# A change to a kernel

A Trainium2 kernel in Tile. Each change is traced through the code before it is run; then its result is given, and at the end why.

## The inputs

From the reference program:

~~~python
D_MODEL = 1024
BATCH = 1
SEQ = 256
DEPTH = 2
CHUNK = 64
Q_BLOCK = 128
MEM_LEN = 256
A_HEADS = 8
A_HEAD_DIM = 64
A_LEFT_CHUNKS = 8
A_BAND = (A_LEFT_CHUNKS + 1) * CHUNK
A_REL_MIN = -(CHUNK - 1)
A_REL_MAX = 256
A_REL_SIZE = A_REL_MAX - A_REL_MIN + 1
B_HEADS = 8
B_Q_LORA = 384
B_KV_LORA = 256
B_NOPE = 64
B_ROPE = 32
B_V = 64
ROPE_BASE = 10000.0
C_HEADS = 8
C_HEAD_DIM = 64
N_BRANCHES = 3
BRANCH_WIDTH = 512
A_COLS = 3 * A_HEADS * A_HEAD_DIM
B_COLS = B_Q_LORA + B_KV_LORA + B_ROPE
C_COLS = 3 * C_HEADS * C_HEAD_DIM
GATE_COLS = N_BRANCHES * D_MODEL
IN_COLS = A_COLS + B_COLS + C_COLS + C_HEADS + GATE_COLS
XA_HEADS = 4
XA_HEAD_DIM = 128
FFN_HIDDEN = ((8 * D_MODEL // 3 + 255) // 256) * 256
LN_EPS = 1e-5
RMS_EPS = 1e-6
kernel_name = "hybrid_chunk_causal_gated_encoder"
~~~

The reference program's inputs, by name, type and shape:

~~~text
x: float32 [1, 256, 1024]
mem: float32 [1, 256, 1024]
positions: int32 [1, 256]
ln_mix_g: float32 [2, 1024]
ln_mix_b: float32 [2, 1024]
w_in: float32 [2, 1024, 6824]
b_gate: float32 [2, 3, 1024]
b_forget: float32 [2, 8]
a_rel_bias: float32 [2, 8, 320]
b_q_norm: float32 [2, 384]
b_kv_norm: float32 [2, 256]
b_w_uq: float32 [2, 384, 768]
b_w_ukv: float32 [2, 256, 1024]
w_branch: float32 [2, 3, 512, 1024]
w_mix_out: float32 [2, 1024, 1024]
ln_xa_g: float32 [2, 1024]
ln_xa_b: float32 [2, 1024]
xa_w_q: float32 [2, 1024, 512]
xa_w_kv: float32 [2, 1024, 1024]
xa_w_o: float32 [2, 512, 1024]
ln_ffn_g: float32 [2, 1024]
ln_ffn_b: float32 [2, 1024]
ffn_w_gu: float32 [2, 1024, 5632]
ffn_w_down: float32 [2, 2816, 1024]
~~~

## The kernel

This version passes the check below. Parts that the changes do not touch are left out, as marked.

~~~python
import math
from contextlib import ExitStack
import concourse.bass as bass
import concourse.tile as tile
from concourse import mybir
from concourse.masks import make_identity
from concourse._compat import with_exitstack
F32 = mybir.dt.float32
F32R = mybir.dt.float32r
I32 = mybir.dt.int32
AF = mybir.ActivationFunctionType
ALU = mybir.AluOpType
AX = mybir.AxisListType
P = 128
L = 2
D = 1024
T = 256
KT = D // P
H = 8
DH = 64
REL = 320
QL = 384
KVL = 256
NOPE = 64
ROPE = 32
QD = NOPE + ROPE
XH = 4
FF = 2816
FT = FF // P
MAGIC = 12582912.0
NEG = -1.0e30
PRIO = 400
ALPHA = (2 * L) ** 0.25
LN_EPS = 1e-5
RMS_EPS = 1e-6
C_A = 0
C_CQ = 1536
C_CKV = C_CQ + QL
C_KR = C_CKV + KVL
C_C = C_KR + ROPE
C_F = C_C + 1536
C_G = C_F + H
class Chunks:
    def __init__(self, nc, raw_pool, split_pool, slot_pool, ahead_load, ahead_split):
        self.nc, self.raw_pool, self.split_pool, self.slot_pool = nc, raw_pool, split_pool, slot_pool
        self.plan, self.raw, self.parts = [], {}, {}
        self.loaded = self.split = self.used = 0
        self.ahead_load, self.ahead_split = ahead_load, ahead_split
    def add(self, kts, cols, pieces, slots=None):
        self.plan.append((kts, cols, pieces, slots))
    def _load(self, i):
        kts, cols, pieces, _ = self.plan[i]
        t = self.raw_pool.tile([P, kts, cols], F32, tag="raw", name=f"raw{i}")
        at = 0
        for src in pieces:
            w = src.shape[1]
            src = src.rearrange("(k p) n -> p k n", p=P)
            for k in range(0, kts, 2 if i < 2 else kts):
                e = k + (2 if i < 2 else kts)
                self.nc.sync.dma_start(t[:, k:e, at : at + w], src[:, k:e, :])
            at += w
        self.raw[i] = t
    def _split(self, i):
        kts, cols, _, slots = self.plan[i]
        raw = self.raw.pop(i)
        pool, tags = (self.split_pool, ("hi", "lo")) if slots is None else (self.slot_pool, slots)
        hi = pool.tile([P, kts, cols], F32R, tag=tags[0], name=f"hi{i}")
        lo = pool.tile([P, kts, cols], F32R, tag=tags[1], name=f"lo{i}")
        for h in range(2):
            c = (slice(None), slice(None), slice(h * cols // 2, (h + 1) * cols // 2))
            if kts % 2 == 0:
                c = (slice(None), slice(h * kts // 2, (h + 1) * kts // 2))
            self.nc.scalar.copy(hi[c], raw[c])
            self.nc.vector.tensor_tensor(
                out=lo[c], in0=raw[c], in1=hi[c].bitcast(F32), op=ALU.subtract
            )
        self.parts[i] = (hi, lo)
    def prefetch(self):
        n = len(self.plan)
        while self.loaded < min(n, self.used + self.ahead_load):
            self._load(self.loaded)
            self.loaded += 1
        while self.split < min(n, self.used + self.ahead_split, self.loaded):
            self._split(self.split)
            self.split += 1
    def next(self):
        i = self.used
        self.used += 1
        self.prefetch()
        while self.split <= i:
            if self.loaded <= self.split:
                self._load(self.loaded)
                self.loaded += 1
            self._split(self.split)
            self.split += 1
        return self.parts.pop(i)
@with_exitstack
def encoder_kernel(
# ... lines 99 to 103 left out
):
    nc = tc.nc
    mm = nc.tensor.matmul
    pool = lambda name, bufs, **kw: ctx.enter_context(tc.tile_pool(name=name, bufs=bufs, **kw))
    const = pool("const", 1)
    resid = pool("resid", 1)
    big = pool("big", 1)
    tmp = pool("tmp", 3)
    vals = pool("vals", 2)
    med = pool("med", 2)
    bcast = pool("bcast", 1)
    probs = pool("probs", 3)
    small = pool("small", 4)
    gate = pool("gate", 2)
    rawp = pool("rawp", 3)
    splitp = pool("splitp", 3)
    dram = pool("dram", 2, space=bass.MemoryType.DRAM)
    ps_mm = pool("ps_mm", 4, space=bass.MemoryType.PSUM)
    ps_at = pool("ps_at", 4, space=bass.MemoryType.PSUM)
    def bank(name):
        return ps_mm.tile([P, 512], F32, tag="mm", name=name)
    def abank(name):
        return ps_at.tile([P, 512], F32, tag="at", name=name)
    def bigtile(slot, name, dt=F32):
        return big.tile([P, 8, T], dt, tag=f"s{slot}", name=name)
    W = Chunks(nc, rawp, splitp, big, 5, 2)
# ... lines 130 to 170 left out
    for t in range(2):
        xt = resid.tile([P, D], F32, tag=f"x{t}", name=f"x{t}")
        for h in range(2):
            c = slice(512 * h, 512 * (h + 1))
            nc.sync.dma_start(xt[:, c], x_in[0, t * P : (t + 1) * P, c])
        x.append(xt)
        if t == 0:
            ident = const.tile([P, P], F32, tag="ident", name="ident")
            make_identity(nc, ident)
            W.ahead_load = 1
            W.prefetch()
    W.ahead_load = 5
    W.prefetch()
    nhalf = const.tile([P, 2], F32, tag="nhalf", name="nhalf")
    nc.gpsimd.memset(nhalf, -0.5)
    mask_b = const.tile([P, 384], F32, tag="mask_b", name="mask_b")
    nc.gpsimd.memset(mask_b, 0.0)
    nc.gpsimd.memset(mask_b[0:64, 64:128], NEG)
    nc.gpsimd.memset(mask_b[0:64, 320:384], NEG)
    tri = const.tile([P, T], F32, tag="tri", name="tri")
    nc.gpsimd.memset(tri, 1.0)
# ... lines 192 to 195 left out
    cc = const.tile([P, 2, ROPE], F32, tag="cc", name="cc")
    ss = const.tile([P, 2, ROPE], F32, tag="ss", name="ss")
    def rotary_tables():
        half = ROPE // 2
        pos_i = const.tile([P, 2], I32, tag="pos_i", name="pos_i")
        nc.sync.dma_start(pos_i, positions)
        pos = const.tile([P, 2], F32, tag="pos", name="pos")
        nc.vector.tensor_copy(pos, pos_i)
        freq = const.tile([P, half], F32, tag="freq", name="freq")
        for i in range(half):
            nc.gpsimd.memset(freq[:, i : i + 1], 10000.0 ** (-i / half))
        halfpi = const.tile([P, 1], F32, tag="halfpi", name="halfpi")
        nc.gpsimd.memset(halfpi, math.pi / 2)
        ang = const.tile([P, 2, half], F32, tag="ang", name="ang")
        for t in range(2):
            nc.vector.tensor_scalar(
                out=ang[:, t], in0=freq, scalar1=pos[:, t : t + 1], scalar2=None, op0=ALU.mult
            )
        n = const.tile([P, 2, half], F32, tag="turn", name="turn")
        nh = const.tile([P, 2, half], F32, tag="turn_h", name="turn_h")
        nc.vector.tensor_scalar(
            out=n, in0=ang, scalar1=1.0 / (2 * math.pi), scalar2=MAGIC, op0=ALU.mult, op1=ALU.add
        )
        nc.vector.tensor_scalar(out=n, in0=n, scalar1=MAGIC, scalar2=None, op0=ALU.subtract)
        nc.vector.tensor_scalar(
            out=nh, in0=n, scalar1=1.0 / 4096, scalar2=MAGIC, op0=ALU.mult, op1=ALU.add
        )
        nc.vector.tensor_scalar(
            out=nh, in0=nh, scalar1=MAGIC, scalar2=4096.0, op0=ALU.subtract, op1=ALU.mult
        )
        nc.vector.tensor_tensor(out=n, in0=n, in1=nh, op=ALU.subtract)
        c1 = 6.28125
        c2 = round((2 * math.pi - c1) * 2**20) / 2**20
        c3 = 2 * math.pi - c1 - c2
        for c in (c1, c2, c3):
            for part in (nh, n):
                nc.vector.scalar_tensor_tensor(
                    out=ang, in0=part, scalar=-c, in1=ang, op0=ALU.mult, op1=ALU.add
                )
        lim = 3.1415925
        nc.vector.tensor_scalar(
            out=ang, in0=ang, scalar1=lim, scalar2=-lim, op0=ALU.min, op1=ALU.max
        )
        nc.scalar.activation(ss[:, :, half:], ang, AF.Sin)
        nc.vector.scalar_tensor_tensor(
            out=n, in0=ang, scalar=-1.0, in1=ang, op0=ALU.mult, op1=ALU.max
        )
        nc.scalar.activation(cc[:, :, 0:half], n, AF.Sin, bias=halfpi, scale=-1.0)
        nc.vector.tensor_copy(cc[:, :, half:], cc[:, :, 0:half])
        nc.vector.tensor_scalar(
            out=ss[:, :, 0:half], in0=ss[:, :, half:], scalar1=-1.0, scalar2=None, op0=ALU.mult
        )
    xTh = const.tile([P, KT, T], F32R, tag="xTh", name="xTh")
    xTl = const.tile([P, KT, T], F32R, tag="xTl", name="xTl")
    def split_out(hi, lo, ps):
        nc.scalar.copy(hi, ps)
        nc.vector.tensor_tensor(out=lo, in0=ps, in1=hi.bitcast(F32), op=ALU.subtract)
    def transpose_in(src, hi, lo, t, name):
        with tc.high_priority(PRIO):
            transpose_in_(src, hi, lo, t, name)
    def transpose_in_(src, hi, lo, t, name):
        for g in range(2):
            ps = abank(f"{name}_t{t}{g}")
            for k in range(4):
                nc.tensor.transpose(
                    ps[:, k * P : (k + 1) * P], src[:, (4 * g + k) * P : (4 * g + k + 1) * P], ident
                )
            split_out(
                hi[:, 4 * g : 4 * g + 4, t * P : (t + 1) * P],
                lo[:, 4 * g : 4 * g + 4, t * P : (t + 1) * P],
                ps.rearrange("p (k q) -> p k q", k=4),
            )
    def ws(ps, w, m, k0, act, kts, start=True, stop=True):
        hi, lo = w
        ah, al = act
        for k in range(kts):
            c = slice(m * P, (m + 1) * P)
            mm(ps, hi[:, k, c], ah[:, k0 + k, :], start=start and k == 0, stop=False)
            mm(ps, hi[:, k, c], al[:, k0 + k, :], start=False, stop=False)
            mm(ps, lo[:, k, c], ah[:, k0 + k, :], start=False, stop=stop and k == kts - 1)
    def as_(ps, w, c, k0, act, t, kts, start=True, stop=True):
        hi, lo = w
        ah, al = act
        s = slice(t * P, (t + 1) * P)
        for k in range(kts):
            mm(ps, ah[:, k0 + k, s], hi[:, k, c], start=start and k == 0, stop=False)
            mm(ps, ah[:, k0 + k, s], lo[:, k, c], start=False, stop=False)
            mm(ps, al[:, k0 + k, s], hi[:, k, c], start=False, stop=stop and k == kts - 1)
    def rstd(dst, src, scale, eps):
        nc.gpsimd.tensor_scalar(
            out=dst, in0=src, scalar1=scale, scalar2=eps, op0=ALU.mult, op1=ALU.add
        )
        nc.gpsimd.tensor_tensor(out=dst, in0=dst, in1=nhalf[:, 0 : dst.shape[1]], op=ALU.pow)
    def load_gains(g, b, name):
        gt = med.tile([P, D], F32, tag="med", name=f"{name}_g")
        bt = med.tile([P, D], F32, tag="med", name=f"{name}_b")
        nc.sync.dma_start(gt, g.partition_broadcast(P))
        nc.sync.dma_start(bt, b.partition_broadcast(P))
        return gt, bt
    def norm_residual(t, ps, gb, name, last=False):
        with tc.high_priority(PRIO):
            norm_residual_(t, ps, gb, name, last)
    def norm_residual_(t, ps, gb, name, last):
        g, b = gb
        xt = x[t]
        st = small.tile([P, 2, 6], F32, tag="st", name=f"{name}_st{t}")
# ... lines 302 to 307 left out
        mv = small.tile([P, 2], F32, tag="mv", name=f"{name}_mv{t}")
        nc.vector.bn_aggr(mv, st.rearrange("p a b -> p (a b)"))
        r = small.tile([P, 1], F32, tag="r", name=f"{name}_r{t}")
# ... lines 311 to 324 left out
    xT = (xTh, xTl)
    def softmax_head(name, s, bias0, bias1, scale):
        p = probs.tile([P, 512], F32, tag="p", name=f"{name}_p")
        nm = small.tile([P, 2], F32, tag="nm", name=f"{name}_nm")
        sm = small.tile([P, 2], F32, tag="sm", name=f"{name}_sm")
        for i, (c, bias) in enumerate(((slice(0, 128), bias0), (slice(128, 384), bias1))):
            nc.vector.tensor_tensor_reduce(
                out=p[:, c], in0=s[:, c], in1=bias, scale=-scale, scalar=3.0e38,
                op0=ALU.add, op1=ALU.min, accum_out=nm[:, i : i + 1],
            )
            nc.scalar.activation(
                p[:, c], p[:, c], AF.Exp, bias=nm[:, i : i + 1], scale=-1.0,
                accum_out=sm[:, i : i + 1],
            )
        nc.vector.reciprocal(sm, sm)
        for i, c in enumerate((slice(0, 128), slice(128, 384))):
            nc.vector.tensor_scalar(
                out=p[:, c], in0=p[:, c], scalar1=sm[:, i : i + 1], scalar2=None, op0=ALU.mult
            )
        return p
    class Heads:
        def __init__(self, name, q, k, v, bias, scale, y):
            self.name, self.q, self.k, self.v, self.bias = name, q, k, v, bias
            self.scale, self.y, self.h, self.o, self.p = scale, y, 0, None, None
        def step(self):
            h = self.h
            if h > H:
                return False
            self.h += 1
            nm = f"{self.name}{h}"
            pt = None
            if h > 0:
                ps = abank(f"{nm}_ptps")
                for i in range(3):
                    c = slice(i * P, (i + 1) * P)
                    nc.tensor.transpose(ps[:, c], self.p[:, c], ident)
                pt = probs.tile([P, 512], F32, tag="pt", name=f"{nm}_pt", bufs=2)
                nc.vector.tensor_copy(pt[:, 0:384], ps[:, 0:384])
            if h < H:
                q, k = self.q(h), self.k(h)
                s = abank(f"{nm}_s")
                mm(s[:, 0:128], q[:, 0:128], k[:, 0:128], start=True, stop=True)
                mm(s[:, 128:384], q[:, 128:256], k, start=True, stop=True)
                b0, b1 = self.bias(h)
                self.p = softmax_head(nm, s, b0, b1, self.scale)
            if h > 0:
                h -= 1
                if h % 2 == 0:
                    self.o = abank(f"{nm}_o")
                rows = slice(64 * (h % 2), 64 * (h % 2) + 64)
                c = slice(h * DH, (h + 1) * DH)
                mm(self.o[rows, 0:256], self.v[0][:, c], pt[:, 0:256], start=True, stop=False)
                mm(self.o[rows, 128:256], self.v[1][:, c], pt[:, 256:384], start=False, stop=True)
                if h % 2 == 1:
                    split_out(self.y[:, h // 2, :], self.y[:, 4 + h // 2, :], self.o[:, 0:256])
            return True
    pending = []
    def heads(n):
        while n and pending:
            if pending[0].step():
                n -= 1
            else:
                pending.pop(0)
    def flush(hd):
        while hd.h <= H:
            heads(1)
    def mixer(l, finish):
        name = f"l{l}"
        qg = bcast.tile([P, QL + KVL], F32, tag="qg", name=name + "qg")
        nc.sync.dma_start(qg[:, 0:QL], b_q_norm[l].partition_broadcast(P))
        nc.sync.dma_start(qg[:, QL:], b_kv_norm[l].partition_broadcast(P))
        bf = bcast.tile([P, H], F32, tag="bf", name=name + "bf")
        nc.sync.dma_start(bf, b_forget[l].partition_broadcast(P))
        hb = bcast.tile([P, 24], F32, tag="hb", name=name + "hb")
        nc.sync.dma_start(hb, b_gate[l])
        nc.vector.tensor_scalar(out=hb, in0=hb, scalar1=0.5, scalar2=None, op0=ALU.mult)
        rel = bigtile(1, name + "rel")
        nc.gpsimd.memset(rel[0:64, :, 0:64], NEG)
# ... lines 403 to 427 left out
        cns, kpe, logf = [], [], small.tile([P, 2, H], F32, tag="logf", name=name + "logf")
        z = small.tile([P, 2, H], F32, tag="z", name=name + "z")
        e = small.tile([P, 2, H], F32, tag="e", name=name + "e")
        for t in range(2):
            cn = tmp.tile([P, 768], F32, tag="tmp", name=f"{name}cn{t}")
            sq = small.tile([P, 2], F32, tag="sq", name=f"{name}sq{t}")
            rs = small.tile([P, 2], F32, tag="rs", name=f"{name}rs{t}")
# ... lines 435 to 443 left out
            kp = small.tile([P, ROPE], F32, tag="kp", name=f"{name}kp{t}")
            kq = small.tile([P, ROPE], F32, tag="kq", name=f"{name}kq{t}")
# ... lines 446 to 457 left out
        nc.scalar.activation(e, e, AF.Ln, bias=1.0)
# ... lines 459 to 475 left out
        fq = small.tile([P, 2, H], F32, tag="fq", name=name + "fq")
        fk = bigtile(4, name + "fk")
        def forget_sums():
            fq_ps = abank(name + "fq")
            mm(fq_ps[:, 0:8], tri[:, 0:128], logf[:, 0, :], start=True, stop=True)
            mm(fq_ps[:, 8:16], tri[:, 128:256], logf[:, 0, :], start=True, stop=False)
            mm(fq_ps[:, 8:16], tri[:, 0:128], logf[:, 1, :], start=False, stop=True)
            nc.vector.tensor_copy(fq.rearrange("p a b -> p (a b)"), fq_ps[:, 0:16])
            fr_ps = abank(name + "fr")
            mm(fr_ps[0:8, 0:256], logf[:, 0, :], tri, start=True, stop=False)
            mm(fr_ps[0:8, 128:256], logf[:, 1, :], tri[:, 0:128], start=False, stop=True)
            fr = gate.tile([H, T], F32, tag="fb", name=name + "fr")
            nc.vector.tensor_scalar(
                out=fr, in0=fr_ps[0:8, 0:256], scalar1=-1.0, scalar2=None, op0=ALU.mult
            )
            fd = dram.tile([H, T], F32, tag="fd", name=name + "fd")
            nc.sync.dma_start(fd, fr)
            nc.sync.dma_start(
                fk.rearrange("p a b -> p (a b)"), fd.rearrange("a b -> (a b)").partition_broadcast(P)
            )
        def qk_pairs(dst, tag):
            for c in range(4):
                w = W.next()
                ps = bank(f"{name}{tag}{c}")
                for m in range(2):
                    ws(ps[:, m * T : (m + 1) * T], w, m, 0, xT, 8)
                nc.scalar.mul(
                    dst[:, 2 * c : 2 * c + 2, :], ps.rearrange("p (m q) -> p m q", m=2),
                    DH**-0.5 if c < 2 else 1.0,
                )
                yield
        def values(tag):
            w0, w1 = W.next(), W.next()
            v = vals.tile([P, 2, 512], F32, tag="v", name=f"{name}{tag}")
            for t in range(2):
                ps = bank(f"{name}{tag}{t}")
                as_(ps, w0, slice(0, 512), 0, xT, t, 4, True, False)
                as_(ps, w1, slice(0, 512), 4, xT, t, 4, False, True)
                nc.scalar.copy(v[:, t, :], ps)
            return [v[:, 0, :], v[:, 1, :]]
        qka = bigtile(0, name + "qka")
        for c, _ in enumerate(qk_pairs(qka, "a")):
            if c == 3:
                latents_in()
        va = values("va")
        ya, yb, yc = (bigtile(i, name + "y" + s, F32R) for i, s in ((7, "a"), (8, "b"), (3, "c")))
        def pair(t, off):
            return lambda h: t[64 * (h % 2) : 64 * (h % 2) + 64, off + h // 2, :]
        ha = Heads(
            name + "a", pair(qka, 0), pair(qka, 4), va,
            lambda h: (rel[:, h, 127::-1], rel[:, h, ::-1]), 1.0, ya,
        )
        pending.append(ha)
        heads(1)
        forget_sums()
        def heads_in(src, dst, tag):
            for hp in range(4):
                ps = abank(f"{name}{tag}bT{hp}")
                for i in range(2):
                    for t in range(2):
                        nc.tensor.transpose(
                            ps[0:QD, (2 * i + t) * P : (2 * i + t + 1) * P],
                            src[t][:, 2 * hp + i, :], ident,
                        )
                nc.scalar.copy(
                    dst[0:QD, 2 * hp : 2 * hp + 2, :], ps[0:QD].rearrange("p (m q) -> p m q", m=2)
                )
        qb, kb = bigtile(5, name + "qb"), bigtile(6, name + "kb")
        qtok = [tmp.tile([P, H, QD], F32, tag="tmp", name=f"{name}qt{t}") for t in range(2)]
        for c in range(2):
            w = W.next()
            for t in range(2):
# ... lines 548 to 552 left out
                ra = small.tile([P, 4, ROPE], F32, tag="ra", name=f"{name}ra{c}{t}", bufs=2)
                rb = small.tile([P, 4, ROPE], F32, tag="rb", name=f"{name}rb{c}{t}", bufs=2)
                bc = lambda z: z.unsqueeze(1).broadcast_to([P, 4, z.shape[1]])
                nc.vector.tensor_tensor(
                    out=ra, in0=v[:, :, NOPE:QD], in1=bc(cc[:, t]), op=ALU.mult
                )
                nc.vector.tensor_tensor(
                    out=rb[:, :, 0:16], in0=v[:, :, NOPE + 16 : QD], in1=bc(ss[:, t, 0:16]), op=ALU.mult
                )
                nc.vector.tensor_tensor(
                    out=rb[:, :, 16:32], in0=v[:, :, NOPE : NOPE + 16], in1=bc(ss[:, t, 16:32]), op=ALU.mult
                )
                nc.vector.tensor_tensor(out=qtok[t][:, hs, NOPE:QD], in0=ra, in1=rb, op=ALU.add)
            heads(1)
        w = W.next()
        vb = vals.tile([P, 2, 512], F32, tag="v", name=f"{name}vb")
        ktok = [tmp.tile([P, H, QD], F32, tag="tmp", name=f"{name}kt{t}") for t in range(2)]
        for t in range(2):
            for c in range(2):
                ps = bank(f"{name}ukv{c}{t}")
                as_(ps, w, slice(512 * c, 512 * (c + 1)), 0, (cTh[:, 3:5], cTl[:, 3:5]), t, 2)
                v = ps.rearrange("p (h d) -> p h d", h=4)
                hs = slice(4 * c, 4 * c + 4)
                nc.scalar.copy(ktok[t][:, hs, 0:NOPE], v[:, :, 0:NOPE])
                nc.vector.tensor_copy(
                    vb[:, t, 256 * c : 256 * (c + 1)].rearrange("p (h d) -> p h d", h=4),
                    v[:, :, NOPE:128],
                )
            nc.gpsimd.tensor_copy(
                ktok[t][:, :, NOPE:QD], kpe[t].unsqueeze(1).broadcast_to([P, H, ROPE])
            )
        heads_in(qtok, qb, "q")
        heads(1)
        qkc = bigtile(2, name + "qkc")
        for c, _ in enumerate(qk_pairs(qkc, "c")):
            heads(1)
            if c == 0:
                heads_in(ktok, kb, "k")
        flush(ha)
        vc = values("vc")
        def forget_bias(h):
            fb = gate.tile([P, 512], F32, tag="fb", name=f"{name}fb{h}")
            nc.gpsimd.tensor_scalar(
                out=fb[:, 0:128], in0=fk[:, h, 0:128], scalar1=fq[:, 0, h : h + 1], scalar2=None,
                op0=ALU.add,
            )
            nc.gpsimd.tensor_scalar(
                out=fb[:, 128:384], in0=fk[:, h, :], scalar1=fq[:, 1, h : h + 1], scalar2=None,
                op0=ALU.add,
            )
            diag = fb.rearrange("p (a b) -> p a b", a=2)[:, :, 0:128]
            nc.gpsimd.affine_select(
                out=diag, in_=diag, pattern=[[0, 2], [-1, 128]], compare_op=ALU.is_ge,
                fill=NEG, base=0, channel_multiplier=1,
            )
            return fb[:, 0:128], fb[:, 128:384]
        hbr = Heads(
            name + "b", lambda h: qb[0:QD, h, :], lambda h: kb[0:QD, h, :], [vb[:, 0, :], vb[:, 1, :]],
            lambda h: (mask_b[:, 0:128], mask_b[:, 128:384]), QD**-0.5, yb,
        )
        hc = Heads(name + "c", pair(qkc, 0), pair(qkc, 4), vc, forget_bias, 1.0, yc)
        pending.extend([hbr, hc])
        acc = bigtile(0, name + "acc")
        mh, ml = bigtile(5, name + "mh", F32R), bigtile(6, name + "ml", F32R)
        for n, (hd, y) in enumerate(((ha, ya), (hbr, yb), (hc, yc))):
            flush(hd)
            for c in range(4):
                if n == 2 and c == 1:
                    memory_in(l)
                w = W.next()
                gps = bank(f"{name}g{n}{c}")
                for m in range(2):
                    ws(gps[:, m * T : (m + 1) * T], w, m, 0, xT, 8)
                    if m == 0:
                        heads(1)
                th = gate.tile([P, 2, T], F32, tag="th", name=f"{name}th{n}{c}")
                for m in range(2):
                    col = n * 8 + 2 * c + m
                    nc.scalar.activation(
                        th[:, m, :], gps[:, m * T : (m + 1) * T], AF.Tanh,
                        bias=hb[:, col : col + 1], scale=0.5,
                    )
                if c % 2 == 0:
                    wb = W.next()
                pps = bank(f"{name}p{n}{c}")
                for m in range(2):
                    ws(pps[:, m * T : (m + 1) * T], wb, 2 * (c % 2) + m, 0, (y[:, 0:4], y[:, 4:8]), 4)
                    if m == 0:
                        heads(1)
                v = pps.rearrange("p (m q) -> p m q", m=2)
                a = acc[:, 2 * c : 2 * c + 2, :]
                dst = a if n == 0 else th
                nc.vector.scalar_tensor_tensor(
                    out=dst, in0=th, scalar=1.0, in1=v, op0=ALU.add, op1=ALU.mult
# ... lines 647 to 657 left out
        return out_proj(4, (mh, ml), 2, gb, name + "mix")
    def out_proj(chunks, act, kts, gb, name, last=False, tail=2, inside=False):
        ps = [[bank(f"{name}o{t}{h}") for h in range(2)] for t in range(2)]
        def part(w, i, t, h):
            a = act(i) if callable(act) else (act[0][:, kts * i :], act[1][:, kts * i :])
            as_(
                ps[t][h], w, slice(512 * h, 512 * (h + 1)), 0, a, t, kts,
                i == 0, i == chunks - 1,
            )
        def finish(t):
            if not last:
                transpose_in(x[t], xTh, xTl, t, name)
        for i in range(chunks - tail):
            w = W.next()
            for t in range(2):
                for h in range(2):
                    part(w, i, t, h)
        rest = [W.next() for _ in range(tail)]
        for t in range(2):
            for h in range(2):
                for j, w in enumerate(rest):
                    if inside and (t, h, j) == (1, 1, tail - 1):
                        finish(0)
                    part(w, chunks - tail + j, t, h)
            norm_residual(t, ps[t], gb, name, last)
        return finish
    memory = {}
    def memory_in(l):
        name = f"x{l}"
        memh, meml = bigtile(1, name + "memh", F32R), bigtile(8, name + "meml", F32R)
        mt = big.tile([P, 2, D], F32, tag="s4", name=name + "mem")
        nc.sync.dma_start(mt, mem[0].rearrange("(t p) d -> p t d", p=P))
        for t in range(2):
            transpose_in(mt[:, t], memh, meml, t, name + "m")
        memory[l] = (memh, meml)
    def cross(l, finish):
        name = f"x{l}"
        gb = load_gains(ln_xa_g[l], ln_xa_b[l], name)
        memT = memory[l]
        qk = bigtile(2, name + "qk")
        def project(i, act, scale, after=()):
            for c in range(2):
                w = W.next()
                ps = bank(f"{name}qk{i}{c}")
                for m in range(2):
                    ws(ps[:, m * T : (m + 1) * T], w, m, 0, act, 8)
                    if (c, m) in after:
                        after[c, m]()
                nc.scalar.mul(
                    qk[:, 4 * i + 2 * c : 4 * i + 2 * c + 2, :],
                    ps.rearrange("p (m q) -> p m q", m=2), scale,
                )
        project(1, memT, 1.0, {(0, 1): lambda: finish(0), (1, 0): lambda: finish(1)})
        project(0, xT, P**-0.5)
        p = bigtile(7, name + "p")
        for h in range(XH):
            s = abank(f"{name}s{h}")
            for t in range(2):
                mm(
                    s[:, t * T : (t + 1) * T], qk[:, h, t * P : (t + 1) * P], qk[:, 4 + h, :],
                    start=True, stop=True,
                )
            nm = small.tile([P, 2], F32, tag="nm", name=f"{name}nm{h}")
            sm = small.tile([P, 2], F32, tag="sm", name=f"{name}sm{h}")
            nc.vector.tensor_reduce(
                out=nm, in_=s.rearrange("p (t k) -> p t k", t=2), axis=AX.X, op=ALU.max, negate=True
            )
            for t in range(2):
# ... lines 726 to 730 left out
            for t in range(2):
                nc.vector.tensor_scalar(
                    out=p[:, 2 * h + t, :], in0=p[:, 2 * h + t, :], scalar1=sm[:, t : t + 1],
                    scalar2=None, op0=ALU.mult,
                )
        pt = bigtile(0, name + "pt").rearrange("p (t a) (b q) -> p t (a b) q", t=2, q=P)
        o = bigtile(3, name + "o", F32R)
        def probs_in(t):
            for hp in range(2):
                ps = abank(f"{name}pp{t}{hp}")
                for i in range(2):
                    for k in range(2):
                        nc.tensor.transpose(
                            ps[:, (2 * i + k) * P : (2 * i + k + 1) * P],
                            p[:, 2 * (2 * hp + i) + t, k * P : (k + 1) * P], ident,
                        )
                nc.vector.tensor_copy(
                    pt[:, t, 4 * hp : 4 * hp + 4, :], ps.rearrange("p (a q) -> p a q", a=4)
                )
        def values_in(t):
            ps = abank(f"{name}o{t}")
            for h in range(XH):
                for k in range(2):
                    mm(
                        ps[:, h * P : (h + 1) * P], v[:, k, h * P : (h + 1) * P],
                        pt[:, t, 2 * h + k, :], start=k == 0, stop=k == 1,
                    )
            s = slice(t * P, (t + 1) * P)
            split_out(o[:, 0:4, s], o[:, 4:8, s], ps.rearrange("p (h q) -> p h q", h=4))
        w0, w1 = W.next(), W.next()
        v = vals.tile([P, 2, 512], F32, tag="v", name=f"{name}v")
        for t in range(2):
            ps = bank(f"{name}v{t}")
            as_(ps, w0, slice(0, 512), 0, memT, t, 4, True, False)
            as_(ps, w1, slice(0, 512), 4, memT, t, 4, False, True)
            nc.scalar.copy(v[:, t, :], ps)
            if t == 0:
                probs_in(0)
        values_in(0)
        probs_in(1)
        ww = [W.next() for _ in range(2)]
        for t in range(2):
            pso = [bank(f"{name}xo{t}{h}") for h in range(2)]
            for j, w in enumerate(ww):
                for h in range(2):
                    as_(
                        pso[h], w, slice(512 * h, 512 * (h + 1)), 0,
                        (o[:, 2 * j : 4], o[:, 4 + 2 * j : 8]), t, 2, j == 0, j == 1,
                    )
            norm_residual(t, pso, gb, name)
            if t == 0:
                values_in(1)
        return lambda t: transpose_in(x[t], xTh, xTl, t, name)
    def ffn(l, finish):
        name = f"f{l}"
        gb = load_gains(ln_ffn_g[l], ln_ffn_b[l], name)
        hh, hl = [], []
        def hidden(c, n, src, t=None):
            i, k = divmod(2 * c, 8)
            if i == len(hh):
                hh.append(bigtile((0, 2, 3)[i], f"{name}hh{i}", F32R))
                hl.append(bigtile((5, 6, 7)[i], f"{name}hl{i}", F32R))
            s = slice(0, T) if t is None else slice(t * P, (t + 1) * P)
            split_out(hh[i][:, k : k + n, s], hl[i][:, k : k + n, s], src)
        FIRST = 2
        finish(0)
        first = []
        for t in range(2):
            gu = [bank(f"{name}gu{t}{c}") for c in range(FIRST)]
            for c in range(FIRST):
                for i in range(2):
                    if t == 0:
                        first.append(W.next())
                    as_(gu[c][:, i * 256 : (i + 1) * 256], first[2 * c + i], slice(0, 256), 0, xT, t, 8)
                    if t == 0 and (c, i) == (1, 0):
                        finish(1)
            h = probs.tile([P, 512], F32, tag="p", name=f"{name}ht{t}")
            for c in range(FIRST):
                a = slice(256 * c, 256 * (c + 1))
                nc.scalar.activation(h[:, a], gu[c][:, 0:256], AF.Silu)
                nc.vector.tensor_tensor(out=h[:, a], in0=h[:, a], in1=gu[c][:, 256:512], op=ALU.mult)
            ps = abank(f"{name}hT{t}")
            for k in range(4):
                nc.tensor.transpose(ps[:, k * P : (k + 1) * P], h[:, k * P : (k + 1) * P], ident)
            hidden(0, 4, ps.rearrange("p (k q) -> p k q", k=4), t)
        for c in range(FIRST, FT // 2):
            g, u = bank(f"{name}g{c}"), bank(f"{name}u{c}")
            for ps in (g, u):
                w = W.next()
                for m in range(2):
                    ws(ps[:, m * T : (m + 1) * T], w, m, 0, xT, 8)
            sg = gate.tile([P, 2, T], F32, tag="th", name=f"{name}sg{c}")
            nc.scalar.activation(sg.rearrange("p m q -> p (m q)"), g, AF.Silu)
            nc.vector.tensor_tensor(
                out=sg.rearrange("p m q -> p (m q)"), in0=sg.rearrange("p m q -> p (m q)"), in1=u,
                op=ALU.mult,
            )
            hidden(c, 2, sg)
        def act(i):
            j, k = divmod(2 * i, 8)
            return hh[j][:, k : k + 2], hl[j][:, k : k + 2]
        return out_proj(FT // 2, act, 2, gb, name, last=l == L - 1, tail=3, inside=True)
    finish = lambda t: transpose_in(x[t], xTh, xTl, t, "x0")
    rotary_tables()
    for l in range(L):
        finish = mixer(l, finish)
        finish = cross(l, finish)
        finish = ffn(l, finish)
_INS = [
    "x", "mem", "positions", "ln_mix_g", "ln_mix_b", "w_in", "b_gate", "b_forget", "a_rel_bias",
# ... lines 841 to 843 left out
def kernel(**inputs):
    import numpy as np
    import concourse.bacc as bacc
    from concourse.bass_utils import run_bass_kernel_spmd
    nc = bacc.Bacc("TRN2", target_bir_lowering=False, num_devices=1, dynamic_dma_scratch_size=1024)
    arrays, args = {}, []
    for name in _INS:
# ... lines 851 to 857 left out
        args.append(
            nc.dram_tensor(f"in_{name}", a.shape, mybir.dt.from_np(a.dtype), kind="ExternalInput").ap()
        )
    o = nc.dram_tensor("out_0", (1, T, D), F32, kind="ExternalOutput").ap()
# ... lines 862 to 866 left out
~~~

## The check

Each version is built for the chip and then run in the instruction-level simulator with its race detector on. The run must end, and the outputs must be finite and agree with the reference within bounds. A version can fail by a data race, a semaphore race, a deadlock, NaN or inf, wrong values, a read of memory that it has not written, or a refusal by the build. The simulator fills memory that was never written with NaN and refuses most reads of bytes that still belong to an earlier tile. Tile gives a tile its slot at its first write; tiles of one tag take their slots in the order in which the code first writes them, while other ready work may be reordered; a deadlock over slots is found when the kernel is built. The race detector takes semaphore waits and drains, with what follows from them, as order. Queue order serves between TensorE's matmuls and transposes, except in the row-tile case below; on another engine it does not order a compute instruction's write after an earlier compute instruction's read, whatever the distance. It also counts as data races, when nothing orders them, two engines on one PSUM bank and 32-partition quadrant, reads included; two matmuls from different row tiles of one tiling mode into one bank and quadrant; and two Pool instructions in which different Q7 cores both read or both write the same 16 partitions, the cores being counted from each operand's start partition. A wait on an engine's compute instruction covers its earlier compute instructions. Most reads of SBUF or PSUM bytes last written under another tensor's name are refused, padding included.

## Change 1, to the kernel above

~~~diff
--- before.py
+++ after.py
@@ -75,11 +75,14 @@
                 out=lo[c], in0=raw[c], in1=hi[c].bitcast(F32), op=ALU.subtract
             )
         self.parts[i] = (hi, lo)
-    def prefetch(self):
+    def load_ahead(self):
         n = len(self.plan)
         while self.loaded < min(n, self.used + self.ahead_load):
             self._load(self.loaded)
             self.loaded += 1
+    def prefetch(self):
+        n = len(self.plan)
+        self.load_ahead()
         while self.split < min(n, self.used + self.ahead_split, self.loaded):
             self._split(self.split)
             self.split += 1
@@ -109,10 +112,10 @@
     resid = pool("resid", 1)
     big = pool("big", 1)
     tmp = pool("tmp", 3)
-    vals = pool("vals", 2)
+    vals = pool("vals", 3)
     med = pool("med", 2)
     bcast = pool("bcast", 1)
-    probs = pool("probs", 3)
+    probs = pool("probs", 2)
     small = pool("small", 4)
     gate = pool("gate", 2)
     rawp = pool("rawp", 3)
@@ -178,9 +181,10 @@
             ident = const.tile([P, P], F32, tag="ident", name="ident")
             make_identity(nc, ident)
             W.ahead_load = 1
-            W.prefetch()
+            W.load_ahead()
+    W.ahead_load = 3
+    W.load_ahead()
     W.ahead_load = 5
-    W.prefetch()
     nhalf = const.tile([P, 2], F32, tag="nhalf", name="nhalf")
     nc.gpsimd.memset(nhalf, -0.5)
     mask_b = const.tile([P, 384], F32, tag="mask_b", name="mask_b")
@@ -265,7 +269,7 @@
                 lo[:, 4 * g : 4 * g + 4, t * P : (t + 1) * P],
                 ps.rearrange("p (k q) -> p k q", k=4),
             )
-    def ws(ps, w, m, k0, act, kts, start=True, stop=True):
+    def ws(ps, w, m, k0, act, kts, start=True, stop=True, at=None):
         hi, lo = w
         ah, al = act
         for k in range(kts):
@@ -273,7 +277,9 @@
             mm(ps, hi[:, k, c], ah[:, k0 + k, :], start=start and k == 0, stop=False)
             mm(ps, hi[:, k, c], al[:, k0 + k, :], start=False, stop=False)
             mm(ps, lo[:, k, c], ah[:, k0 + k, :], start=False, stop=stop and k == kts - 1)
-    def as_(ps, w, c, k0, act, t, kts, start=True, stop=True):
+            if at and k == at[0]:
+                at[1]()
+    def as_(ps, w, c, k0, act, t, kts, start=True, stop=True, at=None):
         hi, lo = w
         ah, al = act
         s = slice(t * P, (t + 1) * P)
@@ -281,6 +287,8 @@
             mm(ps, ah[:, k0 + k, s], hi[:, k, c], start=start and k == 0, stop=False)
             mm(ps, ah[:, k0 + k, s], lo[:, k, c], start=False, stop=False)
             mm(ps, al[:, k0 + k, s], hi[:, k, c], start=False, stop=stop and k == kts - 1)
+            if at and k == at[0]:
+                at[1]()
     def rstd(dst, src, scale, eps):
         nc.gpsimd.tensor_scalar(
             out=dst, in0=src, scalar1=scale, scalar2=eps, op0=ALU.mult, op1=ALU.add
@@ -345,49 +353,47 @@
     class Heads:
         def __init__(self, name, q, k, v, bias, scale, y):
             self.name, self.q, self.k, self.v, self.bias = name, q, k, v, bias
-            self.scale, self.y, self.h, self.o, self.p = scale, y, 0, None, None
-        def step(self):
-            h = self.h
-            if h > H:
-                return False
-            self.h += 1
+            self.scale, self.y, self.done = scale, y, 0
+        def scores(self, h):
             nm = f"{self.name}{h}"
-            pt = None
-            if h > 0:
-                ps = abank(f"{nm}_ptps")
-                for i in range(3):
-                    c = slice(i * P, (i + 1) * P)
-                    nc.tensor.transpose(ps[:, c], self.p[:, c], ident)
-                pt = probs.tile([P, 512], F32, tag="pt", name=f"{nm}_pt", bufs=2)
-                nc.vector.tensor_copy(pt[:, 0:384], ps[:, 0:384])
-            if h < H:
-                q, k = self.q(h), self.k(h)
-                s = abank(f"{nm}_s")
-                mm(s[:, 0:128], q[:, 0:128], k[:, 0:128], start=True, stop=True)
-                mm(s[:, 128:384], q[:, 128:256], k, start=True, stop=True)
-                b0, b1 = self.bias(h)
-                self.p = softmax_head(nm, s, b0, b1, self.scale)
-            if h > 0:
-                h -= 1
-                if h % 2 == 0:
-                    self.o = abank(f"{nm}_o")
-                rows = slice(64 * (h % 2), 64 * (h % 2) + 64)
-                c = slice(h * DH, (h + 1) * DH)
-                mm(self.o[rows, 0:256], self.v[0][:, c], pt[:, 0:256], start=True, stop=False)
-                mm(self.o[rows, 128:256], self.v[1][:, c], pt[:, 256:384], start=False, stop=True)
-                if h % 2 == 1:
-                    split_out(self.y[:, h // 2, :], self.y[:, 4 + h // 2, :], self.o[:, 0:256])
-            return True
-    pending = []
-    def heads(n):
-        while n and pending:
-            if pending[0].step():
-                n -= 1
-            else:
-                pending.pop(0)
+            q, k = self.q(h), self.k(h)
+            s = abank(f"{nm}_s")
+            mm(s[:, 0:128], q[:, 0:128], k[:, 0:128], start=True, stop=True)
+            mm(s[:, 128:384], q[:, 128:256], k, start=True, stop=True)
+            b0, b1 = self.bias(h)
+            self.p = softmax_head(nm, s, b0, b1, self.scale)
+        def turn(self, h):
+            nm = f"{self.name}{h}"
+            ps = abank(f"{nm}_ptps")
+            for i in range(3):
+                c = slice(i * P, (i + 1) * P)
+                nc.tensor.transpose(ps[:, c], self.p[:, c], ident)
+            self.pt = probs.tile([P, 384], F32, tag="pt", name=f"{nm}_pt")
+            nc.vector.tensor_copy(self.pt, ps[:, 0:384])
+        def values(self, h):
+            if h % 2 == 0:
+                self.o = abank(f"{self.name}{h}_o")
+            rows = slice(64 * (h % 2), 64 * (h % 2) + 64)
+            c = slice(h * DH, (h + 1) * DH)
+            pt = self.pt
+            mm(self.o[rows, 0:256], self.v[0][:, c], pt[:, 0:256], start=True, stop=False)
+            mm(self.o[rows, 128:256], self.v[1][:, c], pt[:, 256:384], start=False, stop=True)
+            if h % 2 == 1:
+                split_out(self.y[:, h // 2, :], self.y[:, 4 + h // 2, :], self.o[:, 0:256])
+            self.done += 1
+    line, stage = [], [0]
+    def step():
+        i = stage[0]
+        stage[0] += 1
+        for stg, back in ((Heads.values, 2), (Heads.turn, 1), (Heads.scores, 0)):
+            if 0 <= i - back < len(line):
+                stg(*line[i - back])
     def flush(hd):
-        while hd.h <= H:
-            heads(1)
+        while hd.done < H:
+            step()
+    def queue(hd):
+        stage[0] = min(stage[0], len(line)) if line else 0
+        line.extend((hd, h) for h in range(H))
     def mixer(l, finish):
         name = f"l{l}"
         qg = bcast.tile([P, QL + KVL], F32, tag="qg", name=name + "qg")
@@ -504,7 +510,7 @@
                     DH**-0.5 if c < 2 else 1.0,
                 )
                 yield
-        def values(tag):
+        def values(tag, after=()):
             w0, w1 = W.next(), W.next()
             v = vals.tile([P, 2, 512], F32, tag="v", name=f"{name}{tag}")
             for t in range(2):
@@ -512,6 +518,8 @@
                 as_(ps, w0, slice(0, 512), 0, xT, t, 4, True, False)
                 as_(ps, w1, slice(0, 512), 4, xT, t, 4, False, True)
                 nc.scalar.copy(v[:, t, :], ps)
+                if after:
+                    after[t]()
             return [v[:, 0, :], v[:, 1, :]]
         qka = bigtile(0, name + "qka")
         for c, _ in enumerate(qk_pairs(qka, "a")):
@@ -525,8 +533,8 @@
             name + "a", pair(qka, 0), pair(qka, 4), va,
             lambda h: (rel[:, h, 127::-1], rel[:, h, ::-1]), 1.0, ya,
         )
-        pending.append(ha)
-        heads(1)
+        queue(ha)
+        step()
         forget_sums()
         def heads_in(src, dst, tag):
             for hp in range(4):
@@ -563,7 +571,7 @@
                     out=rb[:, :, 16:32], in0=v[:, :, NOPE : NOPE + 16], in1=bc(ss[:, t, 16:32]), op=ALU.mult
                 )
                 nc.vector.tensor_tensor(out=qtok[t][:, hs, NOPE:QD], in0=ra, in1=rb, op=ALU.add)
-            heads(1)
+            step()
         w = W.next()
         vb = vals.tile([P, 2, 512], F32, tag="v", name=f"{name}vb")
         ktok = [tmp.tile([P, H, QD], F32, tag="tmp", name=f"{name}kt{t}") for t in range(2)]
@@ -582,16 +590,20 @@
                 ktok[t][:, :, NOPE:QD], kpe[t].unsqueeze(1).broadcast_to([P, H, ROPE])
             )
         heads_in(qtok, qb, "q")
-        heads(1)
+        step()
+        hbr = Heads(
+            name + "b", lambda h: qb[0:QD, h, :], lambda h: kb[0:QD, h, :], [vb[:, 0, :], vb[:, 1, :]],
+            lambda h: (mask_b[:, 0:128], mask_b[:, 128:384]), QD**-0.5, yb,
+        )
+        queue(hbr)
         qkc = bigtile(2, name + "qkc")
         for c, _ in enumerate(qk_pairs(qkc, "c")):
-            heads(1)
+            step()
             if c == 0:
                 heads_in(ktok, kb, "k")
-        flush(ha)
-        vc = values("vc")
+        vc = values("vc", (step, step))
         def forget_bias(h):
-            fb = gate.tile([P, 512], F32, tag="fb", name=f"{name}fb{h}")
+            fb = gate.tile([P, 384], F32, tag="fb", name=f"{name}fb{h}")
             nc.gpsimd.tensor_scalar(
                 out=fb[:, 0:128], in0=fk[:, h, 0:128], scalar1=fq[:, 0, h : h + 1], scalar2=None,
                 op0=ALU.add,
@@ -600,18 +612,14 @@
                 out=fb[:, 128:384], in0=fk[:, h, :], scalar1=fq[:, 1, h : h + 1], scalar2=None,
                 op0=ALU.add,
             )
-            diag = fb.rearrange("p (a b) -> p a b", a=2)[:, :, 0:128]
+            diag = fb.rearrange("p (a b) -> p a b", a=3)[:, 0::2, :]
             nc.gpsimd.affine_select(
                 out=diag, in_=diag, pattern=[[0, 2], [-1, 128]], compare_op=ALU.is_ge,
                 fill=NEG, base=0, channel_multiplier=1,
             )
             return fb[:, 0:128], fb[:, 128:384]
-        hbr = Heads(
-            name + "b", lambda h: qb[0:QD, h, :], lambda h: kb[0:QD, h, :], [vb[:, 0, :], vb[:, 1, :]],
-            lambda h: (mask_b[:, 0:128], mask_b[:, 128:384]), QD**-0.5, yb,
-        )
         hc = Heads(name + "c", pair(qkc, 0), pair(qkc, 4), vc, forget_bias, 1.0, yc)
-        pending.extend([hbr, hc])
+        queue(hc)
         acc = bigtile(0, name + "acc")
         mh, ml = bigtile(5, name + "mh", F32R), bigtile(6, name + "ml", F32R)
         for n, (hd, y) in enumerate(((ha, ya), (hbr, yb), (hc, yc))):
@@ -624,7 +632,7 @@
                 for m in range(2):
                     ws(gps[:, m * T : (m + 1) * T], w, m, 0, xT, 8)
                     if m == 0:
-                        heads(1)
+                        step()
                 th = gate.tile([P, 2, T], F32, tag="th", name=f"{name}th{n}{c}")
                 for m in range(2):
                     col = n * 8 + 2 * c + m
@@ -638,7 +646,7 @@
                 for m in range(2):
                     ws(pps[:, m * T : (m + 1) * T], wb, 2 * (c % 2) + m, 0, (y[:, 0:4], y[:, 4:8]), 4)
                     if m == 0:
-                        heads(1)
+                        step()
                 v = pps.rearrange("p (m q) -> p m q", m=2)
                 a = acc[:, 2 * c : 2 * c + 2, :]
                 dst = a if n == 0 else th
@@ -695,19 +703,17 @@
         gb = load_gains(ln_xa_g[l], ln_xa_b[l], name)
         memT = memory[l]
         qk = bigtile(2, name + "qk")
-        def project(i, act, scale, after=()):
+        def project(i, act, scale, after={}):
             for c in range(2):
                 w = W.next()
                 ps = bank(f"{name}qk{i}{c}")
                 for m in range(2):
-                    ws(ps[:, m * T : (m + 1) * T], w, m, 0, act, 8)
-                    if (c, m) in after:
-                        after[c, m]()
+                    ws(ps[:, m * T : (m + 1) * T], w, m, 0, act, 8, at=after.get((c, m)))
                 nc.scalar.mul(
                     qk[:, 4 * i + 2 * c : 4 * i + 2 * c + 2, :],
                     ps.rearrange("p (m q) -> p m q", m=2), scale,
                 )
-        project(1, memT, 1.0, {(0, 1): lambda: finish(0), (1, 0): lambda: finish(1)})
+        project(1, memT, 1.0, {(0, 1): (7, lambda: finish(0)), (1, 1): (2, lambda: finish(1))})
         project(0, xT, P**-0.5)
         p = bigtile(7, name + "p")
         for h in range(XH):
@@ -747,16 +753,20 @@
                 nc.vector.tensor_copy(
                     pt[:, t, 4 * hp : 4 * hp + 4, :], ps.rearrange("p (a q) -> p a q", a=4)
                 )
-        def values_in(t):
-            ps = abank(f"{name}o{t}")
-            for h in range(XH):
+        def values_in(t, hp):
+            ps = abank(f"{name}o{t}{hp}")
+            for i in range(2):
+                h = 2 * hp + i
                 for k in range(2):
                     mm(
-                        ps[:, h * P : (h + 1) * P], v[:, k, h * P : (h + 1) * P],
+                        ps[:, i * P : (i + 1) * P], v[:, k, h * P : (h + 1) * P],
                         pt[:, t, 2 * h + k, :], start=k == 0, stop=k == 1,
                     )
             s = slice(t * P, (t + 1) * P)
-            split_out(o[:, 0:4, s], o[:, 4:8, s], ps.rearrange("p (h q) -> p h q", h=4))
+            split_out(
+                o[:, 2 * hp : 2 * hp + 2, s], o[:, 4 + 2 * hp : 6 + 2 * hp, s],
+                ps[:, 0 : 2 * P].rearrange("p (h q) -> p h q", h=2),
+            )
         w0, w1 = W.next(), W.next()
         v = vals.tile([P, 2, 512], F32, tag="v", name=f"{name}v")
         for t in range(2):
@@ -766,7 +776,8 @@
             nc.scalar.copy(v[:, t, :], ps)
             if t == 0:
                 probs_in(0)
-        values_in(0)
+        values_in(0, 0)
+        values_in(0, 1)
         probs_in(1)
         ww = [W.next() for _ in range(2)]
         for t in range(2):
@@ -777,9 +788,9 @@
                         pso[h], w, slice(512 * h, 512 * (h + 1)), 0,
                         (o[:, 2 * j : 4], o[:, 4 + 2 * j : 8]), t, 2, j == 0, j == 1,
                     )
+                if t == 0:
+                    values_in(1, j)
             norm_residual(t, pso, gb, name)
-            if t == 0:
-                values_in(1)
         return lambda t: transpose_in(x[t], xTh, xTl, t, name)
     def ffn(l, finish):
         name = f"f{l}"
@@ -801,9 +812,10 @@
                 for i in range(2):
                     if t == 0:
                         first.append(W.next())
-                    as_(gu[c][:, i * 256 : (i + 1) * 256], first[2 * c + i], slice(0, 256), 0, xT, t, 8)
-                    if t == 0 and (c, i) == (1, 0):
-                        finish(1)
+                    as_(
+                        gu[c][:, i * 256 : (i + 1) * 256], first[2 * c + i], slice(0, 256), 0, xT, t, 8,
+                        at=(2, lambda: finish(1)) if (t, c, i) == (0, 1, 1) else None,
+                    )
             h = probs.tile([P, 512], F32, tag="p", name=f"{name}ht{t}")
             for c in range(FIRST):
                 a = slice(256 * c, 256 * (c + 1))
@@ -830,7 +842,7 @@
             j, k = divmod(2 * i, 8)
             return hh[j][:, k : k + 2], hl[j][:, k : k + 2]
         return out_proj(FT // 2, act, 2, gb, name, last=l == L - 1, tail=3, inside=True)
-    finish = lambda t: transpose_in(x[t], xTh, xTl, t, "x0")
+    finish = lambda t: transpose_in_(x[t], xTh, xTl, t, "x0")
     rotary_tables()
     for l in range(L):
         finish = mixer(l, finish)
~~~

### Trace

1. The diff, hunk by hunk.
- `Chunks`: `load_ahead` is split out of `prefetch`. Tag `raw`, 3 slots.
- Pools: `vals` goes 2 to 3, `probs` 3 to 2.
- Preamble: loads only, with ahead 1 and then 3, before `ahead_load = 5`.
- `ws` and `as_`: an `at=(k, fn)` callback inside the k loop.
- `Heads`: `step` becomes `scores`, `turn` and `values`, driven by a shared `line` and `stage`. Tags `p`, `pt`, `at`. `queue` sets the stage.
- `values(tag, after)` calls `step` after each `t`. `hbr` is built and queued earlier, and `flush(ha)` before `vc` goes.
- `forget_bias`: `fb` is 384 wide, with a different `diag` view.
- `project` and `ffn`: `finish` moves into the middle of a group.
- `values_in(t, hp)` works on half tiles, with half 1 between weight pairs.
- The initial `finish` calls `transpose_in_` without priority.

2. Loads. With ahead 1, chunk 0 is loaded. With ahead 3, chunks 1 and 2 follow. That makes three `raw` tiles in three slots. The first `W.next()` sets `used` to 1, then `prefetch` loads up to 6 and splits up to 3. Within `prefetch` the writes of raw3 to raw5 are recorded before the splits of raw0 to raw2, but those splits read only raw0 to raw2 and wait on nothing from raw3. Does a slot cycle arise? A later load waits for a split that is free to run, so no cycle comes from here.

3. Space. `vals` grows by 2·512·4 = 4096 bytes per partition. Tag `p` loses 2048. Tag `pt` was two slots of 2048 and is now two of 1536, so it loses 1024. Tag `fb` goes from two of 2048 to two of 1536 and loses 1024. The net is 0 bytes.

4. `fb` view. Before, 512 columns with a=2 took 0:128 and 256:384. Now 384 columns with a=3, `[:, 0::2, :]`, take blocks 0 and 2, which are again 0:128 and 256:384. The two `tensor_scalar` calls write 0:384 first, so every byte read is written under this name.

5. One `Heads` step. The order is `values(i-2)`, `turn(i-1)`, `scores(i)`. `values` reads `self.pt` before `turn` replaces it, and `turn` reads `self.p` before `scores` replaces it. Two slots of `p` suffice: the old tile is read by `turn` before the new one is needed, and the transposes depend on nothing newer. Across a change from `ha` to `hbr` each object holds its own `p` and `pt`.

6. Stage count in layer 0. `queue(ha)`: the line is empty, so stage is 0, and the line has 8 entries. One step gives stage 1. Two steps in the `c` loop of `qb` give 3, and the step after `heads_in(qtok...)` gives 4. `queue(hbr)`: stage is min(4, 8) = 4, line 16. The four `qkc` steps run i = 4..7, stage 8. `vc` steps run i = 8 and 9. At i = 8 `scores` takes `hbr` head 0; `kb` was written at `c == 0`, earlier. At i = 9 `values` takes `ha` head 7, so `ha.done` is 8. `queue(hc)`: min(10, 16) = 10, line 24.

7. Gate loop of layer 0. For n = 0 there are 8 steps, i = 10..17, and i = 17 runs `values(15)`, so `hbr` is done. For n = 1, i = 18..25, and i = 25 runs `values(23)`, so `hc` is done. `flush` adds none. For n = 2 there are 8 more steps, i = 26..33. At i = 26 `values` would need index 24, and `24 < len(line)` is false, so they are empty. Stage ends at 34. `fk` (s4) is last read at i = 23, before `memory_in` writes `mt` at n = 2.

8. Layer 1, `queue(ha)`. Is `line` ever emptied? `line, stage = [], [0]` stands outside `mixer`, and `queue` only extends it. The diff shows no clear, and code left out and unchanged cannot name the new list. So `line` has 24 entries and stage becomes min(34, 24) = 24, which is lower than the 26 that work already done requires. `line` grows to 32.

9. Following that step. At i = 24, `values(line[22])` runs again with layer 0's `hc`, h = 6: a new `at` tile becomes `self.o`, fed from layer 0's `vc` and `pt`. `turn(line[23])` runs again on layer 0's `p`. `scores(line[24])` is the new `ha`. At i = 25, `values(line[23])`, h = 7, is odd, so `split_out(self.y[:, h // 2, :], ...)` writes layer 0's `yc` again.

10. What that late access does to slots. `yc` is `bigtile(3, ...)`, tag `s3`, in `big = pool("big", 1)`: one slot. A tile is released after all its accessors, so layer 0's `yc` now stays live until the second `split_out`, traced in layer 1's mixer. Between them in code order, layer 0's cross makes `o = bigtile(3, name + "o", F32R)`, first written by the `split_out` in `values_in(0, 0)`. It needs the same slot.

11. Could the repeated work be moved ahead of cross, since its inputs are layer 0's? Its `self.o` is an `abank` tile, tag `at`, four slots, and tiles of one tag are first written in code order. It comes after all `at` tiles of layer 0's cross and ffn. The banks of `values_in` are freed only by writes to `o`. The later transposes of `x[t]` into `at` banks depend on `norm_residual`, whose matmuls read `o`. So `o` waits for `yc`'s release, the release waits for the repeated `split_out`, that waits for its bank, and the bank waits on tiles that depend on `o`. The cycle closes on every schedule.

12. Other tags held by the repeat. Layer 0's `vc` stays live in one of three `vals` slots, leaving two for cross's `v` and layer 1's `va`. One `p` slot stays held through ffn's `ht` tiles, which share the other in turn. Neither adds a cycle by itself.

13. `at` callbacks. In `project(1, ...)`, `finish(1)` sits at c = 1, m = 1, k = 2, inside an open group in an `mm` bank; its transposes go to `at` banks, so the group's bits are untouched. `xT` is first read by `project(0, ...)`, later. In `ffn` the matmuls at t = 0 read token columns 0:128 while `finish(1)` writes 128:256.

14. `values_in(1, j)` after pair j writes `o` columns of t = 1 in blocks 2j, 2j+1 and 4+2j, 5+2j. The t = 0 matmuls read other columns, and `probs_in(1)` precedes. Both halves exist before t = 1 reads them. The split bank is read only in 0:256, all written.

15. Weighing. Wrong values from the second pass over `hc` cannot be seen, because the build comes first and the slot cycle of steps 8 to 11 is independent of scheduling. The parts of `cross` and `norm_residual_` left out do not alter it, as the printed writes of `o` already close the cycle. The forecast is a deadlock over slot `s3`, found at the build.

Verdict before the run: it deadlocks (chance of passing: 4 in 100).

### Result

The version deadlocked.

~~~text
DeadlockException: Deadlock detected!
Tile f0_g_3652 (needed by I-3654, InstDMACopy from kernel.py::300) is waiting for a slot of tag 'med' of pool 'med' (bufs=2); all of that tag's slots are held by x0_b_3124, x0_g_3123.
Tile l1rel_5421 (needed by I-5422, InstMemset from kernel.py::408) is waiting for a slot of tag 's1' of pool 'big' (bufs=1); all of that tag's slots are held by hi49_3544.
Tile x0o_3434 (needed by I-3521, InstTensorCopy from kernel.py::255) is waiting for a slot of tag 's3' of pool 'big' (bufs=1); all of that tag's slots are held by l0yc_739.
Tile hi52_3706 (needed by I-3708, InstTensorCopy from kernel.py::73) is waiting for a slot of tag 'hi' of pool 'splitp' (bufs=3); all of that tag's slots are held by hi47_3437, hi48_3445, hi50_3552.
Tile raw55_3704 (needed by I-3705, InstDMACopy from kernel.py::60) is waiting for a slot of tag 'raw' of pool 'rawp' (bufs=3); all of that tag's slots are held by raw52_3542, raw53_3550, raw54_3672.
If the tiles on a line above must be live at the same time, raise bufs= for their tag or give some of them another tag.
  line 874, in kernel: with tile.TileContext(nc) as tc:
~~~

## Trying a fix

Steps 8 to 11 of the trace found this fault: the message's `x0o_3434` waiting for tag `s3`, held by `l0yc_739`, is their cycle; its other lines are waits behind it. A repair must empty the drained `line` before layer 1 queues `ha`, as `queue` then restarts the stage.

~~~diff
--- before.py
+++ after.py
@@ -534,4 +534,5 @@
             lambda h: (rel[:, h, 127::-1], rel[:, h, ::-1]), 1.0, ya,
         )
+        line.clear()
         queue(ha)
         step()
~~~

With `line` empty, `queue(ha)` sets stage 0 in both layers, so layer 1 repeats layer 0's counts and never touches layer 0's `yc`, `vc` or `p`. Nothing is lost: `flush(hc)` has brought `done` to 8 for the last entries. The two later `queue` calls find stages 4 and 10 below lengths 8 and 16. No space is added. The remaining risk is a race or slot wait behind the deadlock, in the callbacks or half tiles; none is evident. Chance of passing: 88 in 100.

The patched version passed the check.

The run confirms that emptying the drained `line` removes the deadlock; it does not prove any single hunk alone, and the patched version was not run on a chip. The patch cures the fault: the last stages of layer 0's `hc` are no longer issued twice. It gives up no part of the change and no overlap, as every entry still in `line` at that point has been through all its stages. It was not `flush(hc)` that brought `hc.done` to 8 but the step at `i = 25` in the gate loop; `flush(hc)` adds no step. Emptying `line` there is also not the only repair: `queue` could drop the drained entries, or `step` could skip a stage that was already issued.

## Why change 1 failed

The rule that decides the case is that a tile's slot frees only after all its accessors, while one tag's tiles are first written in code order. It comes from the stated behaviour of Tile, and the message bears it out. Before the change each `Heads` object kept its own `h`, and `heads` popped a finished one from `pending`, so no finished head could be issued again in the next layer.

On a chip. The build stops while the instructions are being ordered, so no program exists and nothing reaches a chip.

The trace in hindsight. The forecast of a deadlock was right, and by the true cause. Steps 8 to 11 decided it. The counts in steps 6 and 7 (10, 18, 26, 34) agree with the code. Step 11's chain through the `at` banks and `norm_residual` is not spelled out by the message and rested partly on left-out lines of `norm_residual_`. The printed lines close the cycle without it: the four banks of `values_in` fill all four slots of tag `at`, each is freed only by a write to `o`, and the repeated `self.o` comes after them. The patched version keeps the `at` callbacks, the half tiles of `values_in`, the `fb` view and the pool sizes, and its pass settles those doubts for the check. The second pass was never run; its result would go to layer 0's `yc`, which no later line reads.

To carry over. When a popped work list becomes a shared list with an index, run the index by hand into the second layer: check that it stops at the end and that restarting it repeats no finished item, since a late access to an old tile holds its slot.
